# A change to a kernel

A Trainium2 kernel in Tile. Each change is traced through the code before it is run; then its result is given, and at the end why.

## The inputs

From the reference program:

~~~python
D_MODEL = 1024
BATCH = 1
SEQ = 512
DEPTH = 2
GRID_W = 64
NUM_MIXERS = 2
HEAD_DIM = 64
MIX_WIDTH = D_MODEL
A_HEADS = MIX_WIDTH // HEAD_DIM
A_WIN_ROWS = 8
A_WIN_COLS = 16
B_Q_HEADS = MIX_WIDTH // HEAD_DIM
B_KV_HEADS = 4
B_QBLK = 128
ROPE_THETA = 10000.0
ROPE_SECTION = HEAD_DIM // 2
PLE_DIM = 256
NORM_EPS = 1e-6
DEPTH_2 = 1
NSA_HEADS = 8
NSA_KV = 2
NSA_REP = NSA_HEADS // NSA_KV
RWKV_HEADS = 8
NSA_WIDTH = NSA_HEADS * HEAD_DIM
RWKV_WIDTH = RWKV_HEADS * HEAD_DIM
MIX_WIDTH_2 = NSA_WIDTH + RWKV_WIDTH
KV_WIDTH = NSA_KV * HEAD_DIM
ROPE_DIM = HEAD_DIM // 4
ROPE_THETA_2 = 500000.0
CMP_BLOCK = 32
CMP_STRIDE = 16
CMP_HIDDEN = 256
SEL_BLOCK = 64
SEL_TOPK = 8
WINDOW = 512
Q_BLOCK = 128
DECAY_RANK = 64
ICLR_RANK = 64
RWKV_SHIFT_WIDTH = 3 * RWKV_WIDTH + DECAY_RANK + ICLR_RANK
IN_SIZES = (NSA_WIDTH, KV_WIDTH, KV_WIDTH, KV_WIDTH, KV_WIDTH, KV_WIDTH, KV_WIDTH,
            3 * NSA_HEADS, NSA_WIDTH, RWKV_SHIFT_WIDTH, RWKV_WIDTH)
RMS_EPS = 1e-6
def setup_inputs(seed=0):
    out = dict(first_inputs(seed))
    for name, value in second_inputs(seed + 1).items():
        if name != "x":
            out[name + "_2"] = value
    return out
def setup_inputs(seed=0):
    import zlib
    import numpy as np
    out = dict(_drawn_inputs(seed))
    spreads = {}
    factors = {'norm_g': 5.456,
     'a_rpb': 6.865,
     'b_q_norm': 8.0,
     'b_k_norm': 8.0,
     'ple_norm_g': 12.869,
     'cmp_pos_k_2': 8.0,
     'cmp_w1_k_2': 3.064,
     'cmp_w2_k_2': 2.768,
     'cmp_pos_v_2': 5.071,
     'decay_up_2': 8.0,
     'k_k_2': 21.249,
     'gn_w_2': 2.815,
     'gn_b_2': 7.459}
    for name, (base, spread) in spreads.items():
        noise = np.random.default_rng([zlib.crc32(name.encode()), seed]).standard_normal(out[name].shape)
        drawn = base * np.exp(spread * noise) if base else spread * noise
        out[name] = __import__('jax').numpy.asarray(drawn.astype(out[name].dtype))
    for name, factor in factors.items():
        out[name] = (out[name] * factor).astype(out[name].dtype)
    return out
~~~

## The kernel

This version passes the check below. Parts that the changes do not touch are left out, as marked.

~~~python
import math
from contextlib import ExitStack
import numpy as np
import concourse.bass as bass
import concourse.tile as tile
from concourse import mybir
from concourse._compat import with_exitstack
F32 = mybir.dt.float32
F32R = mybir.dt.float32r
I32 = mybir.dt.int32
AF = mybir.ActivationFunctionType
OP = mybir.AluOpType
AX = mybir.AxisListType
S = 512
D = 1024
KT = 8
TT = 4
P = 128
HD = 64
UNIT = 1024
NEG = -1.0e30
EPS = 1e-6
def weight_units():
    units = {}
    def cols(key, w, c0):
        units[key] = (w, [(kt, c0) for kt in range(KT)], 128)
# ... lines 27 to 46 left out
        for hf in range(2):
            for j in range(4):
                block(("wo", l, hf, j), wo, 2 * j, 2, 512 * hf, 512)
        for hf in range(2):
# ... lines 51 to 55 left out
    for hh in range(2):
# ... lines 57 to 72 left out
    for hf in range(2):
# ... lines 74 to 76 left out
UNITS = weight_units()
# ... lines 78 to 98 left out
class Net:
    def __init__(self, ctx, tc, a):
# ... lines 101 to 103 left out
        self.small = ctx.enter_context(tc.tile_pool(name="small", bufs=3))
# ... lines 105 to 107 left out
    def fetch(self, *keys):
        nc = self.nc
        for key in keys:
            if key in self.w:
                continue
            _, ks, n = UNITS[key]
            nk = len(ks)
            raw = self.raw_unit(key)
# ... lines 116 to 126 left out
    def raw_unit(self, key):
        _, ks, n = UNITS[key]
        m = len(ks) * n
        raw = self.turn("wraw").tile([P, UNIT], F32, name="wraw")
# ... lines 131 to 134 left out
    def banks(self, ctx, name, side=None, **tags):
        pool = ctx.enter_context(self.tc.tile_pool(name=name, bufs=1, space=bass.MemoryType.PSUM, side=side, reuse_waits="tile"))
# ... lines 137 to 141 left out
    def cols(self, key, act):
        return next(self.cols_parts(key, act, 1))
# ... lines 144 to 148 left out
        ps = self.bank("mm")
# ... lines 150 to 156 left out
    def rows(self, ps, units, act, t, k0=0):
# ... lines 158 to 213 left out
    def gain(self, pool, name, row, bufs=2):
# ... lines 215 to 219 left out
    def gain_banks(self, pool, name, row):
# ... lines 221 to 223 left out
        one = pool.tile([1, P], F32, name="ones", bufs=1)
        nc.vector.memset(one, 1.0)
        banks = [self.bank("sc") for _ in range(2)]
        for hf, ps in enumerate(banks):
            nc.tensor.matmul(ps, lhsT=one, rhs=g[:, 512 * hf:512 * hf + 512], start=True, stop=True)
        return Columns(banks)
    def act_tile(self, pool, n, dt=F32R):
        return pool.tile([P, KT, S], dt, name="act%d" % n)
    def half_tile(self, n, dt=F32):
        return self.act2.tile([P, 2048], dt, name="half%d" % n)
# ... lines 234 to 239 left out
    def rstd(self, stats, t):
        nc = self.nc
        ms = self.small.tile([P, 1], F32, name="ms")
        nc.vector.tensor_scalar(ms, stats[:, t, 0, 0:1], stats[:, t, 0, 1:2], D * EPS, op0=OP.add, op1=OP.add)
        return self.rsqrt(ms, 1, half_log=5)[:, 0:1]
# ... lines 245 to 248 left out
        for hf in range(2):
# ... lines 250 to 260 left out
    def natural(self, act):
        out = self.new_act()
        nc = self.nc
        engines = iter(TT * (nc.vector.tensor_copy, nc.vector.tensor_copy, nc.scalar.copy, nc.scalar.copy))
        for t in range(TT):
            for a, o in zip(act, out):
                for ks in (slice(0, 4), slice(4, 8)):
                    next(engines)(o[:, ks].rearrange("p k (r c) -> p k r c", r=8)[:, :, :, 16 * t:16 * t + 16],
                                               a[:, ks, t * P:t * P + P].rearrange("p k (c r) -> p k r c", r=8))
        return out
# ... lines 271 to 293 left out
    def ple(self, l, act, pool, pT):
        nc = self.nc
        def ahead(hf):
# ... lines 297 to 299 left out
            for t in range(TT):
                pps = self.bank("sc")
                self.rows(pps, pu, pT, t)
                pp = pool.tile([P, 512], F32, name="pp", bufs=4)
# ... lines 304 to 306 left out
        for hf in range(2):
# ... lines 308 to 310 left out
            for t in range(TT):
                pp = pps[t]
                ps = self.bank("mm")
                self.rows(ps, us, act, t)
                th = pool.tile([P, 512], F32, name="th", bufs=2)
# ... lines 316 to 321 left out
    def load_p(self, l, pool):
        nc = self.nc
        raw = pool.tile([P, 2, S], F32, name="p_raw", bufs=1)
# ... lines 325 to 329 left out
    def silu2(self, pool, ps, name, bufs=2):
        nc = self.nc
        g = pool.tile([P, 512], F32, name=name, bufs=4 if name == "st2" else bufs)
        nc.scalar.activation(g, ps, AF.Tanh, scale=0.5)
        nc.vector.scalar_tensor_tensor(g, g, 1.0, ps, op0=OP.add, op1=OP.mult)
        return g
    def padded(self, pool, name, n, cols=S, zero=None):
        tiles = [pool.tile([P, 2, cols], F32R, name="%s%d" % (name, j), bufs=1) for j in range(n)]
        for t in tiles:
            for e in range(2):
                (zero or self.nc.gpsimd.memset)(t[64 - 64 * e:128 - 64 * e, e].bitcast(F32), 0.0)
        return tiles
    def mixer_a(self, act, oT, pool):
        nc = self.nc
        Kls = self.padded(pool, "a_Kl", 2)
        for qd in range(4):
# ... lines 346 to 348 left out
            for tp in range(2):
                ps = self.bank("mm").rearrange("p (t n) -> p t n", t=2)
                for j in range(2):
                    self.rows(ps[:, j], us, act, 2 * tp + j)
                pv = ps.rearrange("p t (h d) -> p (t h) d", h=4)
                vv = V[:, 2 * tp:2 * tp + 2].rearrange("p t h n -> p (t h) n")
                self.split(vv[:, :, 0:64], vv[:, :, 64:128], pv)
            for i in (2 * qd, 2 * qd + 1):
                ps = self.cols(("a_q", i), act)
                Q = pool.tile([P, 2, S], F32R, name="a_Q", bufs=2)
                for e in range(2):
                    d, o = slice(64 * e, 64 * e + 64), slice(64 - 64 * e, 128 - 64 * e)
                    nc.scalar.mul(Q[d, e], ps[d], 0.125)
                    nc.vector.scalar_tensor_tensor(Q[o, e], ps[d], 0.125, Q[d, e].bitcast(F32), op0=OP.mult, op1=OP.subtract)
                ps = self.cols(("a_k", i), act)
                Kh = pool.tile([P, 2, S], F32R, name="a_Kh", bufs=2)
                Kl = Kls[i % 2]
                for e in range(2):
                    d, o = slice(64 * e, 64 * e + 64), slice(64 - 64 * e, 128 - 64 * e)
                    nc.scalar.copy(Kh[d, e], ps[d])
                    nc.scalar.copy(Kh[o, e], ps[d])
                    nc.vector.tensor_sub(Kl[d, e], ps[d], Kh[d, e].bitcast(F32))
                ps = self.cols(("a_g", i), act)
                g = self.silu2(pool, ps, "a_gate")
                sm = pool.tile([P, S], F32, name="a_sum", bufs=2)
# ... lines 374 to 379 left out
    def a_head(self, pool, Q, Kh, Kl, bias, V, e, out):
        nc = self.nc
        d, o = slice(64 * e, 64 * e + 64), slice(64 - 64 * e, 128 - 64 * e)
# ... lines 383 to 385 left out
        for b in range(4):
# ... lines 387 to 397 left out
            mn = self.small.tile([P, 1], F32, name="a_mn")
            nc.vector.tensor_tensor_reduce(out=w, in0=ps, in1=bias[:, (0, 1, 1, 2)[b]], scale=-1.0, scalar=3e38,
                                           op0=OP.add, op1=OP.min, accum_out=mn)
            den = self.small.tile([P, 1], F32, name="a_den")
            nc.scalar.activation(w, w, AF.Exp, bias=mn, scale=-1.0, accum_out=den)
            rd = self.small.tile([P, 1], F32, name="a_rd")
# ... lines 404 to 419 left out
        nc.scalar.copy(out[d], U[o])
        nc.vector.tensor_tensor(out[d], U[d], out[d], op=OP.add)
    def rope_tables(self, keep, pool, name, scale):
# ... lines 423 to 427 left out
        nc.sync.dma_start(out=g[:, 0], in_=bass.AP(tensor=src.tensor, offset=src.offset, ap=[[0, P], [1, HD]]))
        for hf in range(2):
            nc.sync.dma_start(out=g[:, 1].rearrange("p (s h f) -> p s h f", s=2, h=2)[:, :, hf],
                              in_=bass.AP(tensor=src.tensor, offset=src.offset + 16 - 16 * hf, ap=[[0, P], [32, 2], [1, 16]]))
# ... lines 432 to 439 left out
    def qk_rows(self, pool, us, act, tabs, evac, bank="mm"):
# ... lines 441 to 446 left out
        for tp in range(2):
            ps = self.bank(bank)
            for j in range(2):
                self.rows(ps[:, 256 * j:256 * j + 256], us, act, 2 * tp + j)
                if j == 0 and not early:
                    yield None
            sq = scr("b_scr")
            nc.scalar.activation(sq, ps, AF.Square)
            ss = self.small.tile([P, 8], F32, name="b_ss")
# ... lines 456 to 461 left out
            ts = slice(2 * tp, 2 * tp + 2)
# ... lines 463 to 466 left out
            for tt in range(2):
                for hf in range(2):
                    vw = lambda ap: ap.rearrange("p (h s f e) -> p h s f e", h=4, s=2, f=2)
                    sv = s[:, 2 * tp + tt].rearrange("p (s f e) -> p s f e", s=2, f=2)[:, :, hf]
                    E.tensor_tensor(vw(t2[:, 256 * tt:256 * tt + 256])[:, :, :, hf],
                                            vw(qn[:, 256 * tt:256 * tt + 256])[:, :, :, 1 - hf],
                                            sv[:, None].to_broadcast([P, 4, 2, 16]), op=OP.mult)
            rv = rot[:, ts].rearrange("p t n -> p (t n)")
            nc.vector.tensor_tensor(rv, rv, t2, op=OP.add)
            yield tp
        for pr in range(2):
# ... lines 478 to 481 left out
            yield 2 + pr
    def mixer_b(self, act, oT, pool, last):
        nc = self.nc
        hs = lambda e: slice(64 * e, 64 * e + 64)
# ... lines 486 to 488 left out
        Kh = pool.tile([P, 4, S], F32R, name="b_Kh", bufs=1)
        Kl = self.padded(pool, "b_Kl", 2)
        def put_k(pr, ps):
            for e in range(2):
                k = 2 * pr + e
                nc.scalar.copy(Kh[hs(e), k], ps[hs(e)])
                nc.scalar.copy(Kh[hs(1 - e), k], ps[hs(e)])
# ... lines 496 to 498 left out
        for tp in self.qk_rows(pool, us, act, tk, put_k, "u"):
            if tp > 1:
                continue
            ps = self.bank("mm")
            for j in range(2):
                self.rows(ps[:, 256 * j:256 * j + 256], uv, act, 2 * tp + j)
            vv = V[:, 2 * tp:2 * tp + 2].rearrange("p t h n -> p (t h) n")
            self.split(vv[:, :, 0:64], vv[:, :, 64:128], ps.rearrange("p (h d) -> p h d", d=HD))
        def group(g, Q, gates):
# ... lines 508 to 511 left out
            def put_q(pr, ps):
                for e in range(2):
                    q = pool.tile([P, S], F32R, name="b_Q", bufs=5)
                    nc.scalar.copy(q[hs(gp)], ps[hs(e)])
                    nc.vector.tensor_sub(q[hs(1 - gp)], ps[hs(e)], q[hs(gp)].bitcast(F32))
                    Q.append(q)
            for n in self.qk_rows(pool, us, act, tq, put_q, "sc" if g == 0 else "mm"):
                if n is not None and n > 1:
                    for ps in self.cols_parts(("b_g", 2 * g + n - 2), act, 1 if g == 0 else 2):
                        if ps is None:
                            yield
                    gate = pool.tile([P, S], F32, name="b_gate", bufs=2)
                    nc.scalar.activation(gate, ps, AF.Tanh, scale=0.5)
                    nc.vector.scalar_tensor_tensor(gate, gate, 1.0, ps, op0=OP.add, op1=OP.mult)
                    gates.append(gate)
                yield
        Q, gates = [], []
        for _ in group(0, Q, gates):
            pass
        for g in range(4):
            Qn, gn = [], []
            fill = group(g + 1, Qn, gn) if g < 3 else last
            for pr in range(2):
                i = 2 * g + pr
                for bp in range(2):
                    U = self.bank("u").rearrange("p (b e q) -> p b e q", b=2, e=2)
                    for bb in range(2):
                        if (pr, bp, bb) != (0, 0, 0):
                            next(fill, None)
                        self.b_block(pool, Q[2 * pr:2 * pr + 2], Kh[:, g], Kl[g // 2][:, g % 2], V[:, :, g], 2 * bp + bb, U[:, bb])
                    sm = pool.tile([P, 2, P], F32, name="b_sum", bufs=2)
                    for e in range(2):
                        nc.scalar.copy(sm[hs(e)], U[hs(1 - e), :, e])
                        nc.vector.tensor_tensor(sm[hs(e)], U[hs(e), :, e], sm[hs(e)], op=OP.add)
                    sv = sm.rearrange("p b q -> p (b q)")
                    cs = slice(256 * bp, 256 * bp + 256)
                    nc.gpsimd.tensor_tensor(sv, sv, gates[pr][:, cs], op=OP.mult)
                    self.split(oT[0][:, i, cs], oT[1][:, i, cs], sv, eng_lo=self.pool_sub)
            for _ in fill if g < 3 else ():
                pass
            Q, gates = Qn, gn
    def b_block(self, pool, Q, Kh, Kl, V, b, U):
        nc = self.nc
        Pt = []
        for e in range(2):
# ... lines 557 to 559 left out
            mn = self.small.tile([P, 1], F32, name="b_mn")
            nc.vector.tensor_reduce(mn, ps, axis=AX.X, op=OP.max, negate=True)
            pt = pool.tile([P, S], F32, name="b_P", bufs=6)
            den = self.small.tile([P, 1], F32, name="b_den")
            nc.scalar.activation(pt, ps, AF.Exp, bias=mn, scale=1.0, accum_out=den)
            rd = self.small.tile([P, 1], F32, name="b_rd")
# ... lines 566 to 582 left out
    def bcast(self, pool, name, off, n, tag=None, bufs=1):
        t = pool.tile([P, n], F32, name=tag or name, bufs=bufs)
        src = self.a[name]
        self.nc.sync.dma_start(out=t, in_=bass.AP(tensor=src.tensor, offset=src.offset + off, ap=[[0, P], [1, n]]))
# ... lines 587 to 592 left out
    def middle_norm(self, pool, act, g2, xf, t, stats):
        nc = self.nc
        m = self.small.tile([P, 2], F32, name="mid_m")
# ... lines 596 to 602 left out
        for hf in range(2):
            c = slice(512 * hf, 512 * hf + 512)
            nc.vector.scalar_tensor_tensor(h[:, c], xs[:, c], r[:, 1:2], g2[:, c], op0=OP.mult, op1=OP.mult)
        nc.scalar.mul(xs, xs, r[:, 0:1])
        o = bass.AP(tensor=xf.tensor, offset=xf.offset + 16 * t * D, ap=[[D, 16], [64 * D, 8], [1, D]])
        nc.sync.dma_start(out=o, in_=xs)
        self.transposed(act, h, t)
    def group_rows(self, keys, act, tp, n=256):
        ps = self.bank("mm")
        for j in range(2):
            self.rows(ps[:, 256 * j:256 * j + 256], keys, act, 2 * tp + j)
        return ps
    def rwkv_consts(self, pool):
        nc = self.nc
        for name, shape, n in (("tri", [P, 3, P], 384), ("ind", [P, 2], 2)):
            raw = pool.tile([P, 768], F32, name="rkv", bufs=4)[:, :n]
            nc.sync.dma_start(out=raw, in_=self.a[name].rearrange("p a n -> p (a n)") if n > 2 else self.a[name])
# ... lines 620 to 630 stand in the diff
        t_ = lambda shape, n: pool.tile(shape, F32, name=n, bufs=1)
        return {"GC": t_([P, 4, 8], "GC"), "bonus": t_([P, TT, 8], "bonus"),
                "kw": kw.rearrange("p (t h j n) -> p t h j n", t=4, h=8, j=2),
                "q": self.half_tile(0).rearrange("p (t r n) -> p t r n", t=4, r=4),
# ... lines 635 to 660 stand in the diff
                nc.scalar.dma_start(out=self.d_low[j, t], in_=th)
    def rwkv_mu(self, pool, hh, n0, n1, name):
        mu = pool.tile([P, n1 - n0, 256], F32, name=name, bufs=1)
        src = self.a["shift_mu"]
        self.nc.sync.dma_start(out=mu, in_=bass.AP(tensor=src.tensor, offset=src.offset + 512 * n0 + 256 * hh, ap=[[0, P], [512, n1 - n0], [1, 256]]))
        return mu
    def rwkv_proj(self, act, hh, names, mu, stage):
        nc = self.nc
        for name in names:
            n = "rkv".index(name)
            keys = [("r_" + name, hh, j) for j in range(2)]
            self.fetch(*keys)
            us = [self.w.pop(k) for k in keys]
            for tp in range(2):
                ps = self.group_rows(us, act, tp)
                r = stage(n, tp)
                p2 = ps.rearrange("p (t n) -> p t n", t=2)
                m = mu[:, names.index(name), None, :].to_broadcast([P, 2, 256])
# ... lines 679 to 697 stand in the diff
    def blocks(self, d, i=0, n=P):
        return bass.AP(tensor=d.tensor, offset=d.offset + 4128 * i, ap=[[4128, n], [P, 32], [1, 32]])
    def head_rows(self, d, t, h0, n):
        return bass.AP(tensor=d.tensor, offset=d.offset + (8 * t + h0) * 129 * P, ap=[[P, P], [129 * P, n], [1, P]])
    def rwkv_local(self, pool, hh, t, par, st):
        nc = self.nc
        tmp = lambda: pool.tile([P, 256], F32, name="rt", bufs=13)
        heads = lambda ap: ap.rearrange("p (h d) -> p h d", d=HD)
        V = nc.vector
        G = nc.gpsimd
        cs = slice(256 * hh, 256 * hh + 256)
        low = pool.tile([P, 2, 256], F32, name="low", bufs=2)
        nc.sync.dma_start(out=low, in_=self.d_low[:, t, :, cs].rearrange("j p n -> p j n"))
        raw = pool.tile([P, 3, 256], F32, name="rkv", bufs=4)
        x = pool.tile([P, 3, 256], F32, name="rkv", bufs=4)
        for o, dst, d in zip((1, 0), (raw, x), self.d_raw[hh]):
# ... lines 714 to 716 left out
        V.tensor_tensor(x, x, raw, op=OP.add)
        r, k, v = (x[:, n] for n in range(3))
        nc.sync.dma_start(out=self.d_v[t, :, cs], in_=v)
        G.tensor_tensor(kr, k, par["k_k"], op=OP.mult)
        G.tensor_tensor(km, a1, par["k_a"], op=OP.mult)
# ... lines 722 to 724 left out
        ss = self.small.tile([P, 8], F32, name="l_ss")
# ... lines 726 to 737 left out
        def expo(ps, sign=1.0):
# ... lines 739 to 748 left out
        for pr in range(2):
            o = pb[:, 256 + 2 * pr:258 + 2 * pr]
            w = slice(128 * pr, 128 * pr + 128)
# ... lines 752 to 754 left out
        nc.scalar.activation(st["GC"][:, 2 * hh:2 * hh + 2, 2 * t:2 * t + 2], pb[:, 256:260].rearrange("p (r c) -> p r c", r=2), AF.Exp)
# ... lines 756 to 759 left out
        nc.scalar.copy(st["kw"][:, t, 4 * hh:4 * hh + 4, 0], heads(kr))
        V.tensor_tensor(e1, e1, r, op=OP.mult)
        ps = self.bank("x")
# ... lines 763 to 768 left out
        nc.scalar.copy(st["q"][:, t, 2 * hh:2 * hh + 2], ps[:, 256:512].rearrange("p (r n) -> p r n", r=2))
# ... lines 770 to 772 left out
        ps = self.bank("x")
# ... lines 774 to 779 left out
        for pr in range(2):
            pair = [self.bank("x") for _ in range(2)]
            for j in range(2):
                for i, (lt, rt) in enumerate(((Th, Xh), (Th, Xl), (Tl, Xh))):
                    for e in range(2):
                        d = slice(64 * e, 64 * e + 64)
                        nc.tensor.matmul(pair[e][:, 256 * j:256 * j + 256], lhsT=lt[d, j, pr], rhs=rt[d, :, pr], start=i == 0, stop=i == 2,
                                         skip_group_check=True)
            for e, ps in enumerate(pair):
# ... lines 789 to 794 left out
                d = slice(64 * e, 64 * e + 64)
                nc.tensor.matmul(ps[:, 64:192], lhsT=v[:, P * pr:P * pr + P], rhs=am[:, P:256], start=True, stop=True, skip_group_check=True)
                nc.scalar.copy(st["kw"][:, t, 4 * hh + h, 1], ps[:, 0:64])
                nc.scalar.copy(y0[d, pr], ps[d, 64:192])
        nc.sync.dma_start(out=self.head_rows(self.d_a, t, 4 * hh, 4), in_=ab[:, :, 0])
        for c in range(2):
            w = slice(64 * c, 64 * c + 64)
            nc.sync.dma_start(out=self.d_aq[t, w, 4 * hh:4 * hh + 4], in_=ab[w, :, 1, w])
# ... lines 803 to 810 left out
        G.tensor_tensor(sq, sq, par["r_k"], op=OP.mult)
        V.tensor_reduce(st["bonus"][:, t, 4 * hh:4 * hh + 4], heads(sq), axis=AX.X, op=OP.add)
    def rwkv_triangles(self, pool):
        nc = self.nc
        A = pool.tile([P, 32, 32], F32, name="big4", bufs=3)
        nc.scalar.dma_start(out=A, in_=self.blocks(self.d_a))
        T = pool.tile([P, 32, 32], F32, name="big4", bufs=3)
        nc.vector.memset(T, 0.0)
        nc.vector.memset(T.rearrange("p a b -> p (a b)")[:, 0:1024:33], 1.0)
        return A, T
    def rwkv_solve(self, pool, A, T):
        nc = self.nc
        for s in range(31):
            for j0, j1 in ((0, min(s + 1, 8)), (8, s + 1)):
                if j1 <= j0:
                    continue
                n, w = j1 - j0, 31 - s
                o = pool.tile([P, S], F32, name="KT", bufs=2)[:, :n * w].rearrange("p (j t) -> p j t", j=n)
                tv = T[:, j0:j1, s + 1:]
# ... lines 830 to 835 stand in the diff
    def rwkv_loads(self, pool, t):
        nc = self.nc
        KB, VU = ([pool.tile([P, S], F32, name=n, bufs=b) for _ in range(2)] for n, b in (("KB", 4), ("VU", 4)))
        for b in range(2):
            w, o = slice(64 * b, 64 * b + 64), slice(64 - 64 * b, 128 - 64 * b)
            nc.sync.dma_start(out=KB[b][w], in_=self.d_kb[t, 0, w])
            nc.sync.dma_start(out=KB[b][o], in_=self.d_kb[t, 1, w])
            nc.sync.dma_start(out=VU[b][o], in_=self.d_v[t, w])
        E = pool.tile([P, 8, P], F32, name="big4", bufs=3)
        nc.sync.dma_start(out=E, in_=self.head_rows(self.d_a, t, 0, 8))
        for c in range(4):
            w = slice(32 * c, 32 * c + 32)
            nc.gpsimd.memset(E[w, :, w], 0.0)
        return KB, VU, E
    def rwkv_applied(self, pool, t, st, E):
        nc = self.nc
        T = pool.tile([P, 8, P], F32, name="big4", bufs=3)
        nc.scalar.dma_start(out=T, in_=self.head_rows(self.d_t, t, 0, 8))
# ... lines 854 to 862 left out
        for hh in range(2):
            hs = slice(4 * hh, 4 * hh + 4)
            z = pool.tile([P, 4, 2, HD], F32, name="z", bufs=3)
            nc.scalar.copy(flat(z), apply(T[:, hs], st["kw"][:, t, hs]))
            z2 = pool.tile([P, 4, 2, HD], F32, name="z", bufs=3)
            nc.scalar.copy(flat(z2), apply(E[:, hs], z))
# ... lines 869 to 871 left out
        ps = self.bank("ch").rearrange("p (r n) -> p r n", r=4)
# ... lines 873 to 875 left out
        nc.scalar.copy(KT, ps)
# ... lines 877 to 882 left out
    def rwkv_chain(self, pool, t, s, st, KB, VU, U, KT):
        nc = self.nc
        V, G = nc.vector, nc.gpsimd
        at = lambda e: slice(64 * e, 64 * e + 64)
# ... lines 887 to 905 left out
    def rwkv_gates(self, pool, act):
        nc = self.nc
        for hh in range(2):
            keys = [("r_g", hh, j) for j in range(2)]
            self.fetch(*keys)
            us = [self.w.pop(k) for k in keys]
            for tp in range(2):
                ps = self.group_rows(us, act, tp)
                g = self.silu2(pool, ps, "st2")
                nc.sync.dma_start(out=self.d_rgate[2 * tp:2 * tp + 2, :, 256 * hh:256 * hh + 256].rearrange("t p n -> p t n"),
                                  in_=g.rearrange("p (t n) -> p t n", t=2))
            yield hh
    def rwkv_out(self, pool, t, par, st, s, VU):
        nc = self.nc
        V, G = nc.vector, nc.gpsimd
        at = lambda e: slice(64 * e, 64 * e + 64)
        heads = lambda ap: ap.rearrange("p (h d) -> p h d", d=HD)
        spread = lambda ap: ap.unsqueeze(2).to_broadcast([P, 8, HD])
        tmp = lambda: pool.tile([P, S], F32, name="ct", bufs=2)
# ... lines 925 to 937 left out
        ps = self.bank("ch")
# ... lines 939 to 942 left out
        ss = self.small.tile([P, 8], F32, name="l_ss")
# ... lines 944 to 946 left out
        y = pool.tile([P, S], F32, name="r_y", bufs=1)
# ... lines 948 to 967 left out
    def nsa_keys(self, keep, pool, act, st):
        nc = self.nc
        hs = lambda e: slice(64 * e, 64 * e + 64)
# ... lines 971 to 974 left out
        for n in ("s", "w"):
# ... lines 976 to 980 left out
            for t in range(TT):
# ... lines 982 to 984 left out
                nc.scalar.copy(kx[:, t], ps[:, 0:P])
                vv = V[:, t]
                self.split(vv[:, :, 0:64], vv[:, :, 64:128], ps[:, P:256].rearrange("p (g d) -> p g d", g=2))
                if n == "w":
                    nc.scalar.activation(gl[:, t], ps[:, 256:280], AF.Tanh, scale=0.5)
                yield
# ... lines 991 to 994 left out
            Kh = keep.tile([P, 2, S], F32R, name="n_Kh" + n, bufs=1)
            Kl, = self.padded(keep, "n_Kl" + n, 1)
            for g in range(2):
                nc.scalar.copy(Kh[hs(g), g], ps[hs(g)])
                nc.scalar.copy(Kh[hs(1 - g), g], ps[hs(g)])
# ... lines 1000 to 1003 left out
    def nsa_blocks(self, pool, act, rst):
        nc = self.nc
        hs = lambda e: slice(64 * e, 64 * e + 64)
        for n in ("k", "v"):
            pos = self.pos[n]
            ps = self.cols(("n_%sc" % n,), act)
# ... lines 1010 to 1014 left out
    def nsa_compress(self, keep, pool, rst, st):
        nc = self.nc
        hs = lambda e: slice(64 * e, 64 * e + 64)
        for n in ("k", "v"):
            X = rst["X"]["kv".index(n)]
            ps = self.bank("cu")
            for j in range(4):
                if j:
                    yield
# ... lines 1024 to 1029 left out
            th = pool.tile([P, 124], F32, name="n_th", bufs=1)
            nc.scalar.activation(th, ps[:, :124], AF.Tanh, scale=0.5)
            hid = pool.tile([P, 2, 2, 32], F32, name="n_hid", bufs=1)
            nc.vector.memset(hid, 0.0)
            for nt in range(2):
                nc.vector.scalar_tensor_tensor(hid[:, nt, :, 0:31], th[:, 62 * nt:62 * nt + 62].rearrange("p (g c) -> p g c", g=2), 1.0,
                                               ps[:, 62 * nt:62 * nt + 62].rearrange("p (g c) -> p g c", g=2), op0=OP.add, op1=OP.mult)
            w2 = pool.tile([P, 2, HD], F32, name="n_w2", bufs=1)
            nc.sync.dma_start(out=w2, in_=self.a["cmp_w2_" + n].rearrange("(k p) d -> p k d", p=P))
            ps = self.bank("cu")
            if n == "k":
# ... lines 1041 to 1046 left out
                nc.scalar.mul(Kh[0:64], o, 0.5)
                nc.scalar.mul(Kh[64:128], o, 0.5)
# ... lines 1049 to 1051 left out
            else:
# ... lines 1053 to 1058 left out
                nc.scalar.mul(V[:, :, 0:64], o, 0.5)
                nc.vector.scalar_tensor_tensor(V[:, :, 64:128], o, 0.5, V[:, :, 0:64].bitcast(F32), op0=OP.mult, op1=OP.subtract)
                st["cv"] = V
    def nsa_queries(self, pool, q, g, tp, out, done=None):
        nc = self.nc
        hs = lambda e: slice(64 * e, 64 * e + 64)
        ps = self.bank("mm").rearrange("p (r n) -> p r n", r=2)
# ... lines 1066 to 1068 left out
        for e in range(2):
            o = out(e)
            nc.scalar.copy(o[hs(g)], ps[hs(e)])
# ... lines 1072 to 1074 left out
    def nsa_rows(self, keep, pool, act, rst, st):
# ... lines 1076 to 1078 left out
        for g in range(2):
# ... lines 1080 to 1083 left out
            for tp in range(2):
                ps = self.group_rows(us, act, tp)
                q = pool.tile([P, 2, 256], F32, name="st2", bufs=4)
                nc.scalar.mul(q.rearrange("p t n -> p (t n)"), ps, 0.125)
                qs.append(q)
                yield
            if g == 1:
                self.nsa_scores(keep, pool, 0, rst["Qc"], st)
            halves = [slice(256 * tp, 256 * tp + 256) for tp in range(2)]
            for tp in range(2):
                self.nsa_queries(pool, qs[tp], g, tp, lambda e: rst["Qc"][:, e, :, halves[tp]])
                self.rope16(pool, qs[tp], 4, 2 * tp)
            yield
            for pr in range(2):
                gate = self.silu2(pool, self.cols(("n_g", 2 * g + pr), act), "st2")
                nc.sync.dma_start(out=self.d_ngate[2 * g + pr], in_=gate)
                yield
# ... lines 1101 to 1103 left out
    def nsa_scores(self, keep, pool, g, Qc, st):
# ... lines 1105 to 1107 left out
        ps = self.bank("mm").rearrange("p (b h c) -> p b h c", b=4, h=4)
# ... lines 1109 to 1116 left out
        small = lambda n: pool.tile([P, 16], F32, name=n, bufs=1)
        mx, den, rd = small("n_mx"), small("n_den"), small("n_rd")
        nc.vector.tensor_tensor(pc, ps, wide(0), op=OP.add)
# ... lines 1120 to 1129 left out
    def nsa_group(self, pool, mix, Qr, g, st):
        nc = self.nc
        hs = lambda e: slice(64 * e, 64 * e + 64)
# ... lines 1133 to 1136 left out
        for pr in range(2):
            i = 2 * g + pr
            gate = pool.tile([P, S], F32, name="n_gate", bufs=2)
            nc.sync.dma_start(out=gate, in_=self.d_ngate[i])
            for bp in range(2):
# ... lines 1142 to 1145 left out
                for e in range(2):
                    nc.scalar.copy(sm[hs(e)], U[hs(1 - e), :, e])
                    nc.vector.tensor_tensor(sm[hs(e)], U[hs(e), :, e], sm[hs(e)], op=OP.add)
                sv = sm.rearrange("p b q -> p (b q)")
                cs = slice(256 * bp, 256 * bp + 256)
                nc.gpsimd.tensor_tensor(sv, sv, gate[:, cs], op=OP.mult)
                self.split(mix[:, i, cs], mix[:, 4 + i, cs], sv, eng_lo=self.pool_sub)
                yield 2 * pr + bp
# ... lines 1154 to 1159 left out
        ps = self.bank("tr").rearrange("p (b q) -> p b q", b=TT)
# ... lines 1161 to 1165 left out
    def nsa_block(self, pool, Q, cmp, g, pr, b, st, U):
# ... lines 1167 to 1170 left out
        for j, br in enumerate(("s", "w")):
            Kh, Kl, _ = st[br]
            for e in range(2):
# ... lines 1174 to 1178 left out
                w = pool.tile([P, S], F32, name="n_P", bufs=8)[:, :n]
                mn = self.small.tile([P, 1], F32, name="b_mn")
                nc.vector.tensor_tensor_reduce(out=w, in0=ps[:, :n], in1=self.causal[:, S - n:S], scale=-1.0, scalar=3e38,
                                               op0=OP.add, op1=OP.min, accum_out=mn)
                den = self.small.tile([P, 1], F32, name="b_den")
                nc.scalar.activation(w, w, AF.Exp, bias=mn, scale=-1.0, accum_out=den)
                rd = self.small.tile([P, 1], F32, name="b_rd")
# ... lines 1186 to 1206 left out
    def final(self, pool, mix, xf, out):
        nc = self.nc
        x = []
        for hf in range(2):
# ... lines 1211 to 1214 left out
        for hf, js in ((0, (2, 3)), (1, (2, 3)), (0, (0, 1)), (1, (0, 1))):
# ... lines 1216 to 1227 left out
        for t in (0, 1, 2, 3):
# ... lines 1229 to 1234 left out
            for c in range(2):
                w = slice(512 * c, 512 * c + 512)
# ... lines 1237 to 1239 left out
                else:
                    nc.gpsimd.tensor_tensor(xs, xs, self.g_final[:, w], op=OP.mult)
                    nc.scalar.mul(xs, xs, r)
                nc.sync.dma_start(out=out[t * P:(t + 1) * P, w], in_=xs)
@with_exitstack
def tile_net(ctx: ExitStack, tc: tile.TileContext, a, out, stop=None):
    nc = tc.nc
    N = Net(ctx, tc, a)
    N.act, N.act2 = (ctx.enter_context(tc.tile_pool(name=n, bufs=1)) for n in ("act", "act2"))
    open_pool = lambda name, n=2, side=None: tc.tile_pool(name=name, bufs=n, side=side, reuse_waits="tile")
    N.n_act = 0
    wctx = ctx.enter_context(ExitStack())
    wraw, wpool = (wctx.enter_context(open_pool(n, b)) for n, b in (("wraw", 2), ("wpool", 3)))
    N.pos = {n: N.consts.tile([P, 16], F32, name="n_pos" + n) for n in ("k", "v")}
    xf = N.dram.tile([S, D], F32, name="xf")
# ... lines 1255 to 1258 left out
    N.d_low, N.d_v = d_("d_low", 2, TT, P, S), d_("d_v", TT, P, S)
    N.d_raw = [[d_("d_raw%d%d" % (hh, j), 513, 768) for j in range(2)] for hh in range(2)]
    N.d_aq, N.d_y0 = d_("d_aq", TT, P, 8, HD), d_("d_y0", TT, P, S)
    N.d_kb = d_("d_kb", TT, 2, P, S)
    N.d_a, N.d_t = d_("d_a", 32, 129, P), d_("d_t", 32, 129, P)
    N.d_rgate, N.d_og = d_("d_rgate", TT, P, S), d_("d_og", TT, P, S)
    N.d_qr, N.d_ngate = d_("d_qr", 2, 2, P, 2, S), d_("d_ngate", 4, P, S)
    with ExitStack() as blk:
        N.banks(blk, "psum1", mm=2, sc=2, tr=2, u=2)
        more = [blk.enter_context(open_pool(n, b)) for n, b in (("wraw1", 1), ("wpool1", 2))]
        N.wraw, N.wpool = 2 * [wraw] + 1 * [more[0]], 3 * [wpool] + 2 * [more[1]]
        xpool = blk.enter_context(open_pool("xpool", 1))
        N.x = xpool.tile([P, TT, D], F32, name="x")
        load_x = lambda t, c: nc.sync.dma_start(out=N.x[:, t, c], in_=a["x"][t * P:(t + 1) * P, c])
        with open_pool("n0") as pool:
            act = N.new_act()
            for hf in range(2):
                load_x(0, slice(512 * hf, 512 * hf + 512))
# ... lines 1277 to 1279 left out
            load_x(1, slice(0, D))
            N.fetch(("a_v", 0, 1))
            load_x(2, slice(0, D))
            load_x(3, slice(0, D))
# ... lines 1284 to 1291 left out
        for l in range(2):
            oT = N.new_act()
            with open_pool("pm%d" % l) as pool:
# ... lines 1295 to 1297 left out
                else:
                    N.mixer_b(act, oT, pool, (next(first, None) for _ in range(5)))
# ... lines 1300 to 1302 left out
            with open_pool("pn%d" % l) as pool:
# ... lines 1304 to 1306 left out
                for _ in first:
                    pass
# ... lines 1309 to 1311 left out
                if l == 1:
                    zero = pool.tile([P, D], F32, name="hn", bufs=2)
                    nc.vector.memset(zero[0:1], 0.0)
                    for hh in range(2):
                        nc.sync.dma_start(out=N.d_raw[hh][1][0:1], in_=zero[0:1, :768])
# ... lines 1317 to 1323 left out
                act2 = None
                if l == 0:
                    g = N.gain(pool, "norm_g", 1)
                else:
                    g1, g2 = N.gain(pool, "final_norm_g", 0), N.gain(pool, "norm_g_2", 0)
                stats = N.new_stats()
                for hf, t in N.ple(l, act, pool, pT):
                    if stop == "x%db" % l:
                        continue
                    if l == 0:
# ... lines 1334 to 1339 stand in the diff
                        if act2 is None:
                            act2 = N.new_act()
                        if l == 0:
                            N.norm(pool, act2, g, t, stats)
                        else:
                            N.middle_norm(pool, act2, g2, xf, t, stats)
                if stop == "x%db" % l:
# ... lines 1347 to 1355 stand in the diff
        keep = blk.enter_context(open_pool("keep", 1, side="right"))
        late = blk.enter_context(ExitStack())
        with ExitStack() as st1:
            N.banks(st1, "psum2", mm=3)
            N.tags["cu"] = N.tags["mm"]
            pool = st1.enter_context(open_pool("st1"))
            N.wraw, N.wpool = [wraw], [wpool]
            with open_pool("loc", side="right") as loc, ExitStack() as lps:
                N.banks(lps, "psuml", side="right", xa=1, x=4)
                N.rwkv_consts(loc)
                def stage(n, tp):
                    return [pool.tile([P, 2, 256], F32, name="st2", bufs=4) for _ in range(2)]
                N.rwkv_proj(act, 1, "kv", N.rwkv_mu(loc, 1, 1, 3, "mu"), stage)
                act = N.natural(act)
                st = N.rwkv_state(N.consts)
                N.lo = nc.gpsimd
                for hh in range(2):
                    par = N.rwkv_params(loc, hh)
                    for t in range(TT):
                        N.rwkv_local(loc, hh, t, par, st)
            chn = late.enter_context(open_pool("chn", side="right"))
# ... lines 1377 to 1383 stand in the diff
            nc.sync.dma_start(out=N.centre, in_=a["centre"])
            def chain(ld, s):
                ku = N.rwkv_applied(chn, 0, st, ld[2])
                yield
                for t in range(TT):
                    (KB, VU, _), now = ld, ku
                    if t + 1 < TT:
                        ld = N.rwkv_loads(chn, t + 1)
                        ku = N.rwkv_applied(chn, t + 1, st, ld[2])
                    N.rwkv_chain(chn, t, s, st, KB, VU, *now)
                    used.append(VU)
                    yield
# ... lines 1396 to 1398 left out
            def products():
                N.nsa_blocks(pool, act, st)
                cmp = N.nsa_compress(keep, pool, st, ns)
                for _ in N.nsa_keys(keep, pool, act, ns):
                    next(cmp, None)
                    yield
                for _ in cmp:
                    pass
                for _ in N.rwkv_gates(pool, act):
                    yield
                for _ in N.nsa_rows(keep, pool, act, st, ns):
                    yield
                N.nsa_scores(keep, pool, 1, st["Qc"], ns)
                yield
            steps = chain(ld, s)
            outs = (N.rwkv_out(chn, t, par, st, s, used[t]) for t in range(TT))
            at = iter(((10, 1), (14, 1), (14, 0), (14, 1), (21, 0), (21, 1), (100, 0), (100, 1), (102, 0)))
            nxt = next(at)
            def tail(n):
                nonlocal nxt
                while nxt is not None and nxt[0] <= n:
# ... lines 1420 to 1425 stand in the diff
        Qr = N.act_tile(N.act, 1).rearrange("p (g e r) n -> p g e r n", g=2, e=2)
        with open_pool("st2") as pool, ExitStack() as st2:
            N.banks(st2, "psum3", sc=2, tr=2, u=1)
            N.causal = pool.tile([P, S], F32, name="causal", bufs=1)
            nc.sync.dma_start(out=N.causal, in_=a["causal"])
            for g in range(2):
                for n in N.nsa_group(pool, mixn, Qr[:, g], g, ns):
                    if g == 0:
                        tail(100 + n)
                    if g == 0 and n == 3:
# ... lines 1436 to 1442 left out
            mixr = N.act_tile(N.act2, 0)
            for t in range(TT):
                og, rg = (fin.tile([P, S], F32, name=n, bufs=2) for n in ("og", "rg"))
# ... lines 1446 to 1451 left out
                ts = slice(t * P, t * P + P)
# ... lines 1453 to 1455 left out
def host_extra(a, src, o):
    one = lambda n: np.ascontiguousarray(a[n + "_2"][0])
    src["w_in_2"], src["w_out_2"] = a["w_in_2"][0], a["w_out_2"][0]
    for n in ("k", "v"):
        src["cmp_w1_" + n] = a["cmp_w1_%s_2" % n][0].reshape(2, 16, HD, 256).transpose(1, 0, 2, 3).reshape(2048, 256)
        o["cmp_pos_" + n] = np.ascontiguousarray(a["cmp_pos_%s_2" % n][0].reshape(2, 16, HD).transpose(0, 2, 1).reshape(P, 16))
        o["cmp_w2_" + n] = one("cmp_w2_" + n)
    for n in ("shift_mu", "decay_w0", "decay_up", "iclr_a0", "iclr_up", "k_k", "k_a", "r_k", "gn_w", "gn_b"):
        o[n] = one(n)
# ... lines 1465 to 1472 left out
    o["causal"] = np.concatenate([np.zeros((P, S - P)), np.where(t <= s, 0.0, NEG)], 1).astype(np.float32)
# ... lines 1474 to 1477 left out
    ang = np.arange(S, dtype=np.float32)[:, None] * inv
    rope = np.stack([np.cos(ang), np.sin(ang)]).astype(np.float32).reshape(2, TT, P, 8).transpose(2, 0, 1, 3)
    o["rope_n"] = np.ascontiguousarray(rope)
def host_arrays(i):
# ... lines 1482 to 1493 left out
    tok = np.arange(S)
    perm = (tok % 8) * 64 + tok // 8
    o["x"] = np.ascontiguousarray(a["x"][0][perm])
    pT = a["p"][:, 0][:, perm].transpose(0, 2, 1).reshape(2, 2, P, S).transpose(0, 2, 1, 3)
# ... lines 1498 to 1512 left out
def bias_layout(rpb):
    i, r = np.arange(P) // 8, np.arange(P) % 8
    j, kr = np.arange(256) // 8, np.arange(256) % 8
    out = np.full((16, 3, P, 256), NEG, np.float32)
# ... lines 1517 to 1523 left out
def kernel(**inputs):
# ... lines 1525 to 1529 left out
    out = nc.dram_tensor("out", (S, D), F32, kind="ExternalOutput").ap()
# ... lines 1531 to 1533 left out
    return r.results[0]["out"].reshape(1, S, D)
~~~

## The check

Each version is built for the chip and then run in the instruction-level simulator with its race detector on. The run must end, and the outputs must be finite and agree with the reference within bounds. A version can fail by a data race, a semaphore race, a deadlock, NaN or inf, wrong values, a read of memory that it has not written, or a refusal by the build. The simulator fills memory that was never written with NaN and refuses most reads of bytes that still belong to an earlier tile. Tile gives a tile its slot at its first write; tiles of one tag take their slots in the order in which the code first writes them, while other ready work may be reordered; a deadlock over slots is found when the kernel is built.

## Change 1, to the kernel above

~~~diff
--- before.py
+++ after.py
@@ -620,11 +620,13 @@
             r = pool.tile(shape, F32R, name=name, bufs=1)
             nc.vector.tensor_copy(r.rearrange("p a n -> p (a n)") if n > 2 else r, raw)
             setattr(self, name + "_r", r)
-        zero = pool.tile([P, 768], F32, name="rkv", bufs=4)
-        nc.vector.memset(zero, 0.0)
+    def zero_inverses(self, pool):
+        nc = self.nc
+        zero = pool.tile([P, 512], F32, name="zero", bufs=1)
+        nc.gpsimd.memset(zero, 0.0)
         for t in range(TT):
             for h in range(2):
-                nc.sync.dma_start(out=self.head_rows(self.d_t, t, 4 * h, 4), in_=zero[:, :512].rearrange("p (h n) -> p h n", h=4))
+                nc.sync.dma_start(out=self.head_rows(self.d_t, t, 4 * h, 4), in_=zero.rearrange("p (h n) -> p h n", h=4))
     def rwkv_state(self, pool):
         kw = self.act_tile(self.act2, 0, F32).rearrange("p k n -> p (k n)")
         xs = self.half_tile(1)
@@ -635,26 +637,32 @@
                 "X": [xs[:, 992 * j:992 * j + 992].rearrange("p (l g c) -> p l g c", l=16, g=2) for j in range(2)]}
     def rwkv_lowrank(self, buf, act):
         nc = self.nc
-        ps = self.cols(("r_wa",), act)
-        raw, d = buf[:, 0], buf[:, 1]
-        nc.scalar.copy(raw.rearrange("p (r t c) -> p t c r", r=8, t=TT), ps.rearrange("p (t c r) -> p t c r", t=TT, r=8))
         mu = self.small.tile([P, 1], F32, name="wa_mu", bufs=1)
         nc.sync.dma_start(out=mu, in_=bass.AP(tensor=self.a["shift_mu"].tensor, offset=self.a["shift_mu"].offset + 1536,
                                               ap=[[1, P], [1, 1]]))
-        nc.vector.tensor_sub(d[:, 1:], raw[:, :S - 1], raw[:, 1:])
-        nc.vector.tensor_scalar(d[:, 0:1], raw[:, 0:1], -1.0, None, op0=OP.mult)
-        nc.vector.scalar_tensor_tensor(d, d, mu, raw, op0=OP.mult, op1=OP.add)
+        rest = self.small.tile([P, 1], F32, name="wa_rest", bufs=1)
+        nc.vector.tensor_scalar(rest, mu, -1.0, 1.0, op0=OP.mult, op1=OP.add)
+        ms = []
         for j, (up, row) in enumerate((("decay_up", "decay_w0"), ("iclr_up", "iclr_a0"))):
+            m, one = buf[:, 3 + 2 * j], 64 - 64 * j
+            nc.gpsimd.memset(m[64 - 64 * j:128 - 64 * j], 0.0)
+            nc.sync.dma_start(out=m[64 * j:64 * j + 64], in_=self.a[up])
+            nc.sync.dma_start(out=m[one:one + 1], in_=bass.AP(tensor=self.a[row].tensor, offset=self.a[row].offset, ap=[[S, 1], [1, S]]))
+            l = buf[:, 2 + 2 * j]
+            nc.gpsimd.memset(l[64 - 64 * j:128 - 64 * j], 0.0)
+            nc.gpsimd.memset(l[one:one + 1], 1.0)
+        ps = self.cols(("r_wa",), act)
+        d = buf[:, 0]
+        nc.scalar.mul(d, ps, rest)
+        nc.vector.scalar_tensor_tensor(d[:, 1:], ps[:, :S - 1], mu, d[:, 1:], op0=OP.mult, op1=OP.add)
+        for j in range(2):
             l, m = buf[:, 2 + 2 * j], buf[:, 3 + 2 * j]
-            nc.scalar.activation(l[0:64], d[64 * j:64 * j + 64], AF.Tanh if j == 0 else AF.Copy)
-            nc.vector.memset(l[64:65], 1.0)
-            nc.sync.dma_start(out=m[0:64], in_=self.a[up])
-            nc.sync.dma_start(out=m[64:65], in_=bass.AP(tensor=self.a[row].tensor, offset=self.a[row].offset,
-                                                        ap=[[S, 1], [1, S]]))
+            w = slice(64 * j, 64 * j + 64)
+            nc.scalar.activation(l[w], d[w], AF.Tanh if j == 0 else AF.Copy)
             for t in range(TT):
                 ps = self.bank("sc")
-                nc.tensor.matmul(ps, lhsT=l[0:65, t * P:t * P + P], rhs=m[0:65], start=True, stop=True)
-                th = buf[:, 6 + t % 2]
+                nc.tensor.matmul(ps, lhsT=l[:, t * P:t * P + P], rhs=m, start=True, stop=True)
+                th = buf[:, (1, 6, 7)[(4 * j + t) % 3]]
                 nc.scalar.activation(th, ps, AF.Tanh, scale=0.5)
                 c = -0.5 * math.exp(-0.5) if j == 0 else 0.5
                 nc.vector.tensor_scalar(th, th, c, -abs(c), op0=OP.mult, op1=OP.add)
@@ -679,19 +687,11 @@
                 nc.scalar.copy(r[0], p2)
                 nc.vector.tensor_tensor(r[1], p2, m, op=OP.mult)
                 nc.gpsimd.tensor_tensor(r[0], r[0], r[1], op=OP.subtract)
-                for t in range(2 * hh):
+                for t in range(2):
                     for d, a in zip(self.d_raw[hh], r):
-                        o = bass.AP(tensor=d.tensor, offset=d.offset + (1 + 16 * (2 * tp + t)) * 768 + 256 * n, ap=[[768, 16], [64 * 768, 8], [1, 256]])
+                        o = (1 + (16, P)[hh] * (2 * tp + t)) * 768 + 256 * n
+                        o = bass.AP(tensor=d.tensor, offset=d.offset + o, ap=[[[768, 16], [64 * 768, 8]], [[768, P]]][hh] + [[1, 256]])
                         nc.sync.dma_start(out=o, in_=a[:, t])
-    def rwkv_proj_first(self, act, mu):
-        raw = [self.act_tile(self.act, j, F32).rearrange("p k n -> p (k n)") for j in range(2)]
-        full = [a[:, :TT * 768].rearrange("p (t n) -> p t n", t=TT) for a in raw]
-        self.rwkv_proj(act, 0, "rkv", mu, lambda n, tp: [a[:, 2 * tp:2 * tp + 2, 256 * n:256 * n + 256] for a in full])
-        for t in range(TT):
-            for d, a in zip(self.d_raw[0], full):
-                o = bass.AP(tensor=d.tensor, offset=d.offset + (1 + 16 * t) * 768, ap=[[768, 16], [64 * 768, 8], [1, 768]])
-                self.nc.sync.dma_start(out=o, in_=a[:, t])
-        return [a[:, TT * 768:].rearrange("p (a t n) -> p a t n", a=2, t=2) for a in raw]
     def rwkv_params(self, pool, hh):
         par = {n: self.bcast(pool, n, 256 * hh, 256) for n in ("k_k", "k_a", "r_k")}
         return par
@@ -830,6 +830,7 @@
                 nc.vector.tensor_tensor(o, T[:, j0:j1, s:s + 1].to_broadcast([P, n, w]), A[:, s:s + 1, s + 1:].to_broadcast([P, n, w]),
                                         op=OP.mult)
                 nc.vector.tensor_tensor(tv, tv, o, op=OP.subtract)
+            yield
         for t in range(TT):
             w = slice(32 * t, 32 * t + 32)
             nc.scalar.dma_start(out=self.blocks(self.d_t, 32 * t, 32), in_=T[w])
@@ -1334,6 +1335,8 @@
                         N.stats_half(pool, stats, hf, t)
                         if hf == 0 and t > 1:
                             ropes[t - 2][1]()
+                        if (hf, t) == (1, 0):
+                            N.zero_inverses(pool)
                     else:
                         N.middle_half(pool, stats, g1, hf, t)
                     if hf == 1:
@@ -1347,9 +1350,11 @@
                     return dump()
                 act = act2
                 if l == 1:
-                    rest = N.rwkv_proj_first(act, N.rwkv_mu(pool, 0, 0, 3, "mu0"))
+                    ring = lambda n, tp: [pool.tile([P, 512], F32, name="pp", bufs=4).rearrange("p (t n) -> p t n", t=2) for _ in range(2)]
+                    N.rwkv_proj(act, 0, "rkv", N.rwkv_mu(pool, 0, 0, 3, "mu0"), ring)
+                    act = N.natural(act)
                     N.rwkv_lowrank(pool.tile([P, 8, S], F32, name="low", bufs=1), act)
-                    N.rwkv_proj(act, 1, "r", N.rwkv_mu(pool, 1, 0, 1, "mu1"), lambda n, tp: [a[:, tp] for a in rest])
+                    N.rwkv_proj(act, 1, "r", N.rwkv_mu(pool, 1, 0, 1, "mu1"), ring)
         if stop == "xf":
             return dump()
     with ExitStack() as blk:
@@ -1377,7 +1382,7 @@
             N.banks(late, "psumc", side="right", ch=2, cs=1)
             sv = N.rwkv_triangles(chn)
             ld = N.rwkv_loads(chn, 0)
-            N.rwkv_solve(chn, *sv)
+            [0 for _ in N.rwkv_solve(chn, *sv)]
             par = {n: N.bcast(chn, n, 0, S) for n in ("gn_w", "gn_b")}
             s = N.rwkv_states(chn)
             N.centre = chn.tile([P, P], F32, name="centre", bufs=1)
@@ -1420,6 +1425,7 @@
                     next(steps if nxt[1] else outs, None)
                     nxt = next(at, None)
             for n, _ in enumerate(products()):
+                pass
                 tail(n)
         wctx.close()
         mixn = N.act_tile(N.act, 0)
~~~

### Trace

1. The hunks, in order.
 - `rwkv_consts` loses its zero tile (tag `rkv`). The new `zero_inverses` uses a [P,512] tile `zero`, a gpsimd memset and eight DMAs to `d_t`.
 - `rwkv_lowrank` drops the permuting copy. It adds `wa_rest`, prefills `buf` 2..5 with zeros, ones and weights, contracts over 128 partitions, and rotates `th` over `buf` 1, 6, 7.
 - `rwkv_proj` stores for both `hh`, with a row layout chosen by `hh`. `rwkv_proj_first` is removed.
 - `rwkv_solve` gains a `yield`.
 - `zero_inverses` is called in layer 0 at (hf, t) = (1, 0).
 - The l == 1 tail uses a `ring` over tag `pp` and now calls `act = N.natural(act)`.
 - The solve call becomes a list comprehension. `pass` is added before `tail(n)`.

2. `zero_inverses`. The tile is 2 KiB per partition, and `zero.rearrange("p (h n) -> p h n", h=4)` gives [P,4,128]. `head_rows(d_t, t, 4h, 4)` is [P,4,P], so the shapes agree. The (t, h) pairs 0,0 to 3,1 cover heads 0 to 31 of `d_t`. The call sits under `if l == 0:` beside `stats_half`, so it is traced once and before `rwkv_solve` stores to `d_t`. `d_t` is a tile, so the later diagonal-block DMA is ordered behind it. This closes.

3. Low-rank prefill.
 - For j = 0, `m = buf[:,3]`: rows 64:128 are zeroed, rows 0:64 hold `decay_up`, and row 64 holds `decay_w0`. `l = buf[:,2]`: rows 64:128 are zeroed and row 64 is 1.
 - For j = 1, `m = buf[:,5]`: rows 0:64 are zeroed, rows 64:128 hold `iclr_up`, and row 0 holds `iclr_a0`. `l = buf[:,4]`: row 0 is 1.
 - The activation then fills `l[w]` with w = 0:64 or 64:128. All 128 rows of both operands are written before the matmul, and the zero rows add nothing. The overlaps of memset and DMA are write-after-write within one tile, and Tile orders them.

4. Low-rank arithmetic. `rest` = 1 - mu and `nc.scalar.mul(d, ps, rest)` gives (1-mu)x. The next line adds mu times the previous column into `d[:, 1:]`. The old form was x + mu(prev - x), with column 0 equal to (1-mu)x, so they are identical. Only one tensor input comes from PSUM, which VectorE allows. The `th` indices for 4j+t = 0, 1, 2, 3, 7 are 1, 6, 7, 1, 6. None is 0, 2, 3, 4 or 5, so `d`, `l` and `m` survive. The shift requires natural token order, which the new `natural` call before it supplies.

5. `rwkv_proj` stores.
 - For hh = 0 the offset is (1+16(2tp+t))·768 + 256n with `[[768,16],[64*768,8],[1,256]]`. Partition 8c+r goes to row 1+16T+c+64r. The host has `perm = (tok % 8) * 64 + tok // 8`, so device token 128T+8c+r is true token 64r+16T+c. This matches, and the call precedes `natural`.
 - For hh = 1 the offset is (1+128T)·768 with `[[768,P],[1,256]]`, so partition p goes to row 1+128T+p. This needs an `act` in natural order. The "r" call in the l == 1 block comes after the new `natural`, so it matches. The "kv" call in the next block uses the same `act`, so it matches too.

6. The ring. `pp` has `bufs=4` with [P,512] tiles, as in `ple`. Each (name, tp) takes two tiles, writes both, stores them and frees them. The first of the third pair waits only on finished DMAs. This closes.

7. The solve. `[0 for _ in N.rwkv_solve(chn, *sv)]` exhausts the generator, so the 31 steps and the final stores are all traced. The `pass` is inert.

8. Who else converts token order? The printed lines of the `st1` block read `N.rwkv_proj(act, 1, "kv", ...)`, then `act = N.natural(act)`, then `st = N.rwkv_state(N.consts)`. Does the diff remove that second call? The hunks at 1347 and 1377 have after-offsets of +3 and, following two more added lines, +5. No hunk lies between them, so the call stays.

9. Effect on order. `natural` sends position i to (i%8)·64 + i//8. For i = 1 the first application gives 64. A second sends 64 to 8. With three octal digits abc becoming cab, the map has order 3, so two applications do not cancel. `products()` would therefore take NSA keys, rows and gates from scrambled tokens: wrong values if the kernel ever ran.

10. Effect on slots. The body of `new_act` is left out, but the removed code constrains it. `rwkv_proj_first` first wrote `act_tile(self.act, j, F32)` for j = 0, 1 while `act` was still read by its own projections and later calls. With `bufs=1` that was possible only if `act` lay in the `act2` pool. The old single `natural` then had to write the `act` pool, since its source occupied `act2`. Now the first `natural` goes from `act2` to `act`. The second reads from `act`, so its output must use `act2`; a same-pool output would block on its own source.

11. What follows it in `act2`? `rwkv_state` takes `kw = self.act_tile(self.act2, 0, F32)`, `half_tile(1)` for `X` and `half_tile(0)` for `q`. That is 16 + 8 + 8 = 32 KiB, the size of one hi/lo pair. The pool has `bufs=1`, so each of these needs the release of the `act2` tile of the same tag.

12. Can that release come first? `kw` is first written in `rwkv_local` by `nc.scalar.copy(st["kw"][:, t, ...])`. The new `act` is read later by `nsa_blocks`, `nsa_keys`, `rwkv_gates` and `nsa_rows`. A release depends on all accessors, so `kw` waits for the last `nsa_rows` projection. Could those reads be scheduled ahead? `nsa_blocks` must fill `X`, which wants a half tile of `act2`. `nsa_compress` reads `X` into a `cu` bank, and `N.tags["cu"] = N.tags["mm"]` ties it to the three `mm` banks. Those banks are first written in code order, so the later `act` projections queue behind a bank whose matmuls wait for `X`, and `X` waits for those projections. If `act2` holds the low part as half tiles, as the sizes suggest, this is a closed cycle.

13. Weighing. The low-rank rewrite, the stores, the ring and the zero tile all hold. The remaining fault is the second `natural`. It moves `act` into the pool whose slots `rwkv_state` takes while `act` is still needed, and a cycle over slots is found at build, ahead of any value. If the unseen `new_act` used tags that let the reads slip ahead, the doubled permutation would still give finite, wrong output. The forecast is a deadlock found by the build, with wrong values as the alternative.

Verdict before the run: it deadlocks (chance of passing: 4 in 100).

### Result

The version deadlocked.

~~~text
DeadlockException: Deadlock detected!
Tile n_hid_10927 (needed by I-10928, InstMemset from kernel.py::1034) is waiting for a slot of tag 'n_hid' (without tag= or offset=, a tile's tag is its name) of pool 'st1' (bufs=1); all of that tag's slots are held by n_hid_10735.
Tile n_w2_10931 (needed by I-10932, InstDMACopy from kernel.py::1039) is waiting for a slot of tag 'n_w2' (without tag= or offset=, a tile's tag is its name) of pool 'st1' (bufs=1); all of that tag's slots are held by n_w2_10739.
Tile k_k_9660 (needed by I-9661, InstDMACopy from kernel.py::586) is waiting for a slot of tag 'k_k' (without tag= or offset=, a tile's tag is its name) of pool 'loc' (bufs=1); all of that tag's slots are held by k_k_9038.
Tile k_a_9662 (needed by I-9663, InstDMACopy from kernel.py::586) is waiting for a slot of tag 'k_a' (without tag= or offset=, a tile's tag is its name) of pool 'loc' (bufs=1); all of that tag's slots are held by k_a_9040.
Tile r_k_9664 (needed by I-9665, InstDMACopy from kernel.py::586) is waiting for a slot of tag 'r_k' (without tag= or offset=, a tile's tag is its name) of pool 'loc' (bufs=1); all of that tag's slots are held by r_k_9042.
Tile act0_9033 (needed by I-9103, InstTensorCopy from kernel.py::760) is waiting for a slot of tag 'act0' (without tag= or offset=, a tile's tag is its name) of pool 'act2' (bufs=1); all of that tag's slots are held by act0_9016.
Tile half0_9037 (needed by I-9116, InstTensorCopy from kernel.py::769) is waiting for a slot of tag 'half0' (without tag= or offset=, a tile's tag is its name) of pool 'act2' (bufs=1); all of that tag's slots are held by half0_9014.
Tile rkv_9509 (needed by I-9511, InstDMACopy from kernel.py::714) is waiting for a slot of tag 'rkv' (without tag= or offset=, a tile's tag is its name) of pool 'loc' (bufs=4); all of that tag's slots are held by rkv_9047, rkv_9201, rkv_9355, rkv_9508.
[cut]
~~~

## Trying a fix

Steps 8 to 12 found this fault. The printed part of the cut message shows act0_9033 (kernel.py::760, kw) waiting for act0_9016 and half0_9037 (line 769, q) for half0_9014 in act2. A repair must drop the second conversion, because the new stores and low-rank shift need the first.

~~~diff
--- before.py
+++ after.py
@@ -1372,5 +1372,4 @@
                     return [pool.tile([P, 2, 256], F32, name="st2", bufs=4) for _ in range(2)]
                 N.rwkv_proj(act, 1, "kv", N.rwkv_mu(loc, 1, 1, 3, "mu"), stage)
-                act = N.natural(act)
                 st = N.rwkv_state(N.consts)
                 N.lo = nc.gpsimd
~~~

One natural call remains, so the activation likely stays in the act pool and kw, X and q can take act2 without waiting for its later readers. Tokens are permuted once, as the hh = 1 row stores and the later products require. No tile or space is added. The remaining risk is a hidden fault in the left-out body of new_act, or in the zero tile or low-rank rewrite; steps 2 to 7 found none. Chance of passing: 88 in 100.

The patched version passed the check.

The patched version passed the check, which confirms the cause; it was not run on a chip. The patch cures the fault: one conversion remains, and nothing of the change is given up. The forecast's placing of the activation in the `act` pool rests on the left-out body of `new_act`. Neither the low-rank rewrite nor the other hunks were tested alone.

## Why change 1 failed

The rule that decides the case comes from `bufs=1` and the message's slot waits: with one slot per tag, a new tile waits until the holder's last access is done. That deadlocks only where the last access itself depends, directly or through other waits, on the new tile.

Before the change, `natural` ran once, in the `st1` block. Its output likely lay outside `act2`, so `rwkv_state` could take that pool while `products()` still had its reads ahead. With the change, the call in the `st1` block became a second conversion, and its output took the slots `act0` and `half0` of `act2`, which the message shows held while `kw` and `q` wait for them; that these holders are that output is inferred from the pass without the call.

On a chip. The build stops while the instructions are being ordered, so no program exists and nothing reaches a chip.

The trace in hindsight. The forecast of a deadlock was right. Step 8 decided it by finding the surviving second call, and steps 10 to 12 carried it to the slots of `act2`. Steps 10 and 11 inferred pool and tags from the left-out body of `new_act`; the message bears out the pool and the tags `act0` and `half0`. Step 12's route through `X` and the banks also leans on left-out lines and remains likely, with the held `n_hid_10735` as support. The double permutation of step 9 recounts correctly (1 to 64 to 8) but was never run; the patched version applies `natural` once, after the `hh = 0` projections of `rwkv_proj`.

To carry over. When a change moves a conversion such as `natural` earlier, check that the old call is gone, and follow which `bufs=1` pool each output lands in against the tiles that later code takes from that pool while the output is still read.
